# A change to a kernel

A Trainium2 kernel in Tile. Each change is traced through the code before it is run; then its result is given, and at the end why.

## The inputs

From the reference program:

~~~python
D_MODEL = 1024
BATCH = 1
SEQ = 256
DEPTH = 1
GRID_W = 64
DA_HEADS = 4
DA_HEAD_DIM = 64
DA_V_DIM = 2 * DA_HEAD_DIM
DA_WIDTH = DA_HEADS * DA_V_DIM
Q_BLOCK = 128
ROPE_THETA = 10000.0
NA_HEADS = 8
NA_HEAD_DIM = 64
NA_WIDTH = NA_HEADS * NA_HEAD_DIM
NA_KH_MAX = 8
NA_KW = 16
N_BRANCHES = 2
IN_COLS = 3 * DA_WIDTH + 3 * NA_WIDTH + N_BRANCHES * D_MODEL
IN_SPLITS = (DA_WIDTH, 2 * DA_WIDTH, 3 * DA_WIDTH,
             3 * DA_WIDTH + NA_WIDTH, 3 * DA_WIDTH + 2 * NA_WIDTH,
             3 * DA_WIDTH + 3 * NA_WIDTH)
N_EXPERTS = 32
TOP_K = 4
D_EXPERT = 1024
SWIGLU_ALPHA = 1.702
SWIGLU_LIMIT = 7.0
MOE_BLOCK = 256
LN_EPS = 1e-5
RMS_EPS = 1e-5
DEEPNORM_ALPHA = (2 * DEPTH) ** 0.25
DEEPNORM_BETA = (8 * DEPTH) ** -0.25
kernel_name = "hybrid_diffattn_natten_moe_deepnorm"
_drawn_inputs = setup_inputs
def setup_inputs(seed: int = 0) -> dict:
    key = jax.random.key(seed)
    ks = jax.random.split(key, 24)
    L = DEPTH
    f32 = jnp.float32
    def nrm(k, shape, s):
        return jax.random.normal(k, shape, f32) * s
    col_scale = jnp.concatenate([
        jnp.ones((2 * DA_WIDTH,), f32), jnp.full((DA_WIDTH,), DEEPNORM_BETA, f32),
        jnp.ones((2 * NA_WIDTH,), f32), jnp.full((NA_WIDTH,), DEEPNORM_BETA, f32),
        jnp.ones((N_BRANCHES * D_MODEL,), f32)])
    return {
        "x": nrm(ks[0], (BATCH, SEQ, D_MODEL), 1.0),
        "w_in": nrm(ks[1], (L, D_MODEL, IN_COLS), D_MODEL ** -0.5) * col_scale,
        "b_in": nrm(ks[2], (L, IN_COLS), 0.02),
        "lambda_q1": nrm(ks[3], (L, DA_HEAD_DIM), 0.1),
        "lambda_k1": nrm(ks[4], (L, DA_HEAD_DIM), 0.1),
        "lambda_q2": nrm(ks[5], (L, DA_HEAD_DIM), 0.1),
        "lambda_k2": nrm(ks[6], (L, DA_HEAD_DIM), 0.1),
        "subln_g": 1.0 + nrm(ks[7], (L, DA_V_DIM), 0.02),
        "rpb": nrm(ks[8], (L, NA_HEADS, 2 * NA_KH_MAX - 1, 2 * NA_KW - 1), 0.02),
        "w_branch_da": nrm(ks[9], (L, DA_WIDTH, D_MODEL), DA_WIDTH ** -0.5),
        "w_branch_na": nrm(ks[10], (L, NA_WIDTH, D_MODEL), NA_WIDTH ** -0.5),
        "w_out": nrm(ks[11], (L, D_MODEL, D_MODEL), D_MODEL ** -0.5) * DEEPNORM_BETA,
        "ln1_g": 1.0 + nrm(ks[12], (L, D_MODEL), 0.02),
        "ln1_b": nrm(ks[13], (L, D_MODEL), 0.02),
        "w_router": nrm(ks[14], (L, D_MODEL, N_EXPERTS), D_MODEL ** -0.5),
        "b_router": nrm(ks[15], (L, N_EXPERTS), 0.01),
        "w_mlp1": nrm(ks[16], (L, N_EXPERTS, D_MODEL, 2 * D_EXPERT), D_MODEL ** -0.5),
        "b_mlp1": nrm(ks[17], (L, N_EXPERTS, 2 * D_EXPERT), 0.02),
        "w_mlp2": nrm(ks[18], (L, N_EXPERTS, D_EXPERT, D_MODEL), D_EXPERT ** -0.5) * DEEPNORM_BETA,
        "b_mlp2": nrm(ks[19], (L, N_EXPERTS, D_MODEL), 0.02),
        "ln2_g": 1.0 + nrm(ks[20], (L, D_MODEL), 0.02),
        "ln2_b": nrm(ks[21], (L, D_MODEL), 0.02),
    }
def setup_inputs(seed=0):
    import zlib
    import numpy as np
    out = dict(_drawn_inputs(seed))
    spreads = {}
    factors = {'lambda_q1': 4.462,
     'lambda_k1': 3.372,
     'lambda_q2': 47.733,
     'subln_g': 4.156,
     'rpb': 48.772,
     'b_router': 3.014,
     'b_mlp1': 8.0,
     'b_mlp2': 6.504,
     'ln2_g': 8.718,
     'ln2_b': 8.107}
    for name, (base, spread) in spreads.items():
        noise = np.random.default_rng([zlib.crc32(name.encode()), seed]).standard_normal(out[name].shape)
        drawn = base * np.exp(spread * noise) if base else spread * noise
        out[name] = __import__('jax').numpy.asarray(drawn.astype(out[name].dtype))
    for name, factor in factors.items():
        out[name] = (out[name] * factor).astype(out[name].dtype)
    return out
~~~

## The kernel

This version passes the check below. Parts that the changes do not touch are left out, as marked.

~~~python
import math
from contextlib import ExitStack
import concourse.bass as bass
import concourse.tile as tile
from concourse import mybir
from concourse._compat import with_exitstack
from concourse.masks import make_identity
F32 = mybir.dt.float32
F32R = mybir.dt.float32r
I32 = mybir.dt.int32
AF = mybir.ActivationFunctionType
ALU = mybir.AluOpType
AX = mybir.AxisListType
T = 256
D = 1024
NE = 32
CAP = 62
SL = 2 * CAP
RING = 11
SPL = 4
PLAIN = {("m1", (0, 1)): 1, ("m1", (0, 3)): 1, ("m1", (1, 1)): 1, ("m1", (1, 3)): 1}
ALPHA = 2.0 ** 0.25
LN_EPS = 1e-5
LAM_INIT = 0.8 - 0.6 * math.exp(-0.3 * 0)
LIMIT = 7.0
SIG = 1.702
NEG = -1.0e30
@with_exitstack
def block_kernel(ctx: ExitStack, tc: tile.TileContext, x, xT, w_in, cols_in, b_v, lam_v,
# ... lines 30 to 32 left out
    keep = ctx.enter_context(tc.tile_pool(name="keep", bufs=1))
    ringp = ctx.enter_context(tc.tile_pool(name="ring", bufs=RING))
    splp = ctx.enter_context(tc.tile_pool(name="spl", bufs=SPL))
    big = ctx.enter_context(tc.tile_pool(name="big", bufs=1))
    pp = ctx.enter_context(tc.tile_pool(name="pp", bufs=1, space=bass.MemoryType.PSUM))
    def act(o, i, f=AF.Copy, **kw):
        return nc.scalar.activation(o, i, f, **kw)
    def tt(o, a, b, op):
        return nc.vector.tensor_tensor(out=o, in0=a, in1=b, op=op)
    def bc(src, parts=128):
        n = src.shape[-1]
        return bass.AP(tensor=src.tensor, offset=src.offset, ap=[[0, parts], [1, n]])
    chunks = []
    for g in range(10):
# ... lines 47 to 52 left out
    for s in range(4):
        chunks.append((w_out[s * 256:(s + 1) * 256, :].rearrange("(k p) c -> p k c", p=128), 2))
    N1 = len(chunks)
    def m1c(e, h):
        return [(w1[e, c * 256:(c + 1) * 256, h * 1024:(h + 1) * 1024].rearrange("(k p) c -> p k c", p=128), 2)
                for c in range(4)]
    def m2c(e, h):
        return [(w2[e, c * 512:(c + 1) * 512, h * 512:(h + 1) * 512].rearrange("(k p) c -> p k c", p=128), 4)
                for c in range(2)]
    seq = []
    for e in range(NE):
        a, b = [[("m1", e, h, c) for c in range(4)] for h in range(2)]
        c, d = [[("m2", e - 1, h, c) for c in range(2) if e] for h in range(2)]
        if e < NE - 1:
            seq += a + c + b + d
        else:
            seq += a + c[:1] + b + c[1:] + d + [("m2", e, h, c) for h in range(2) for c in range(2)]
    for kind, e, h, c in seq:
        chunks.append((m1c if kind == "m1" else m2c)(e, h)[c])
    NCH = len(chunks)
    ring = {}
    EXTRA = (N1, N1 + 1)
    queue = [i for i in range(NCH) if i not in EXTRA]
    def feed(pool=None, i=None, eng=nc.sync):
        if pool is None:
            if not queue:
                return
            i = queue.pop(0)
        src, k = chunks[i]
        t = (pool or ringp).tile([128, 2048], F32, name="extra" if pool else "ring")
        v = t.rearrange("p (k c) -> p k c", k=k)
        if i == 0:
            for j in range(4):
                eng.dma_start(v[:, j], src[:, j])
        else:
            eng.dma_start(v, src)
        ring[i] = t
    def refill(i):
        if i not in EXTRA:
            feed()
    def plain(i, u):
        return i == NCH - 1 and u == 0 or N1 + 1 < i < NCH - 1 and PLAIN.get((seq[i - N1][0], seq[i - N1][2:])) == u
    parts = {}
    def split_h(i, u):
        s = ring[i][:, u * 1024:(u + 1) * 1024]
        if plain(i, u):
            ws = (s,)
        else:
            ws = (splp.tile([128, 1024], F32R, name="wh"), splp.tile([128, 1024], F32R, name="wl"))
            for c in pieces(i):
                act(ws[0][:, c], s[:, c])
        k = chunks[i][1] // 2
        parts[i, u] = [w.rearrange("p (k c) -> p k c", k=k) for w in ws]
    def split_l(i, u):
        s = ring[i][:, u * 1024:(u + 1) * 1024]
        if not plain(i, u):
            h, l = [w.rearrange("p k c -> p (k c)") for w in parts[i, u]]
            for c in pieces(i):
                tt(l[:, c], s[:, c], h[:, c].bitcast(F32), ALU.subtract)
    def pieces(i):
        return [slice(0, 512), slice(512, 1024)] if i == 0 else [slice(None)]
    def split(i):
        if i < NCH and (i, 0) not in parts:
            for u in range(2):
                split_h(i, u)
                split_l(i, u)
    def wsplit(i):
        k = chunks[i][1] // 2
        p = [parts.pop((i, u)) for u in range(2)]
        return [lambda r, cols=slice(None), n=n: p[r // k][n][:, r % k, cols] for n in range(2)]
    def operand(i, r):
        k = chunks[i][1] // 2
        p = parts[i, r // k]
        return len(p) == 1, [w[:, r % k] for w in p]
    ident = keep.tile([128, 128], F32, name="ident")
    lstrict = keep.tile([128, 128], F32, name="lstrict")
    ones = keep.tile([128, 128], F32, name="ones")
    eps = keep.tile([128, 1], F32, name="eps")
    warm = keep.tile([128, 1], F32, name="warm")
    maskM = keep.tile([128, 2, NE], F32, name="maskM")
    gates = keep.tile([128, 2, NE], F32, name="gates")
    posm = keep.tile([128, 2, NE], F32, name="posm")
    most = keep.tile([1, 1], I32, name="most")
    wr = keep.tile([128, 8, NE], F32, name="wr")
    br = keep.tile([NE, 2], F32, name="br")
    make_identity(nc, ident)
    nc.vector.memset(ones, 1.0)
    nc.vector.memset(eps, LN_EPS)
# ... lines 141 to 143 left out
    def preload(f, after):
        act(warm[0:1], after, f, scale=0.0, bias=eps[0:1])
    def norm_stats(halves):
        st = keep.tile([128, 2, 6], F32, name="bnst", bufs=2)
        for h, v in enumerate(halves):
            nc.vector.bn_stats(out=st[:, h, :], in_=v)
        mv = keep.tile([128, 4], F32, name="bnmv", bufs=2)
        nc.vector.bn_aggr(out=mv[:, 0:2], in_=st)
        act(mv[:, 2:3], mv[:, 1:2], AF.Sqrt, bias=eps)
        nc.vector.reciprocal(out=mv[:, 3:4], in_=mv[:, 2:3])
        return mv
    def norm_apply(dst, src, mv, g, b):
        for h in range(2):
            nc.vector.scalar_tensor_tensor(out=dst[h], in0=src[h], scalar=mv[:, 0:1], in1=g[h],
                                           op0=ALU.subtract, op1=ALU.mult)
        for h in range(2):
            nc.vector.scalar_tensor_tensor(out=dst[h], in0=dst[h], scalar=mv[:, 3:4], in1=b[h],
                                           op0=ALU.mult, op1=ALU.add)
    def halves(v):
        return [v[:, h * 512:(h + 1) * 512] for h in range(2)]
    after = {}
    def at(key, f, *a):
        after.setdefault(key, []).append((f, a))
    def run_after(key):
        for f, a in after.pop(key, ()):
            f(*a)
    p1_scope = ctx.enter_context(ExitStack())
    p1 = p1_scope.enter_context(tc.tile_pool(name="p1", bufs=1))
    xTt = big.tile([128, 8, T], F32, name="xTt", tag="an")
    col = keep.tile([128, 57], F32, name="col")
    binT, gcol, g1col, b1col = col[:, 0:40], col[:, 40:41], col[:, 41:49], col[:, 49:57]
    cst = p1.tile([128, 2 * T + 64], F32, name="cst")
    cs = cst[:, 0:2 * T].rearrange("p (a t) -> p a t", a=2)
    msk = cst[:, 2 * T:]
    lamt = p1.tile([128, 4, 64], F32, name="lamt")
    def load_x(q):
        nc.scalar.dma_start(xTt[:, 2 * q:2 * q + 2],
                            xT[256 * q:256 * q + 256, :].rearrange("(k p) t -> p k t", p=128))
# ... lines 182 to 191 left out
    bv = [p1.tile([128, 1, 512], F32, name="bv", tag="nb", bufs=3) for j in range(2)]
    for j in range(2):
        nc.gpsimd.dma_start(bv[j][:, 0], bc(b_v[j]))
    XH = big.tile([128, 8, T], F32R, name="XH", tag="xh")
    XL = big.tile([128, 8, T], F32R, name="XL", tag="xl")
    for q in range(4):
        s = slice(2 * q, 2 * q + 2)
        act(XH[:, s], xTt[:, s])
        tt(XL[:, s], xTt[:, s], XH[:, s].bitcast(F32), ALU.subtract)
        if q == 0:
            split(0)
    nlam = p1.tile([128, 1], F32, name="nlam")
    lt = p1.tile([128, 2, 64], F32, name="lt")
    ls = p1.tile([128, 2], F32, name="ls")
    def neg_lam():
        tt(lt[:, 0], lamt[:, 0], lamt[:, 1], ALU.mult)
        tt(lt[:, 1], lamt[:, 2], lamt[:, 3], ALU.mult)
        nc.vector.tensor_reduce(out=ls, in_=lt, axis=AX.X, op=ALU.add)
        act(ls, ls, AF.Exp)
        tt(nlam, ls[:, 1:2], ls[:, 0:1], ALU.subtract)
        nc.vector.tensor_scalar(nlam, nlam, -LAM_INIT, None, op0=ALU.add)
        nc.vector.tensor_scalar(gcol, gcol, 1.0 - LAM_INIT, None, op0=ALU.mult)
    qk_da = big.tile([128, 8, T], F32, name="qk_da", tag="qkd")
    qk_na = big.tile([128, 8, T], F32, name="qk_na", tag="qkn")
    vt = [big.tile([128, 2, 512], F32, name=f"v{j}") for j in range(2)]
    pj = {}
    def proj_t(i):
        g, s = divmod(i, 2)
        wh, wl = wsplit(i)
        if s == 0:
            pj[g] = pp.tile([128, 4, T], F32, name="pj", bufs=2)
        for k in range(4):
            kk = s * 4 + k
            for c in range(4):
                cc = slice(c * 128, (c + 1) * 128)
                for j, (a, b) in enumerate(((wh, XH), (wl, XH), (wh, XL))):
                    nc.tensor.matmul(pj[g][:, c], lhsT=a(k, cc), rhs=b[:, kk],
                                     start=(kk == 0 and j == 0 and c % 2 == 0),
                                     stop=(kk == 7 and j == 2), skip_group_check=True)
    def proj_v(i):
        g, s = divmod(i, 2)
        wh, wl = wsplit(i)
        if s == 0:
            pj[g] = pp.tile([128, 2, 512], F32, name="pj", bufs=2)
        for k in range(4):
            kk = s * 4 + k
            for h in range(2):
                hh = slice(h * 128, (h + 1) * 128)
                for j, (a, b) in enumerate(((XH, wh), (XH, wl), (XL, wh))):
                    nc.tensor.matmul(pj[g][:, h], lhsT=a[:, kk, hh], rhs=b(k),
                                     start=(kk == 0 and j == 0), stop=(kk == 7 and j == 2),
                                     skip_group_check=True)
    def evac_t(g, dst, f=AF.Identity):
        for c in range(4):
            act(dst[:, c], pj[g][:, c], f, bias=binT[:, 4 * g + c:4 * g + c + 1])
    def rope(dst, g):
        cb = cs[:, 0:1].to_broadcast([128, 2, T])
        for u in range(2):
            qb = p1.tile([128, 2, T], F32, name="qb", tag="pr", bufs=2)
# ... lines 251 to 253 left out
            tm = p1.tile([128, 2, T], F32, name="tm", tag="w", bufs=2)
# ... lines 255 to 260 left out
    def evac_v(g, j):
        tt(vt[j], pj[g], bv[j].to_broadcast([128, 2, 512]), ALU.add)
    SC, W, WT = {}, {}, {}
    aTsq = big.tile([128, 2, 4, T], F32, name="aTsq", tag="nh")
    aT, sq = aTsq[:, 0], aTsq[:, 1]
    PV = {}
    def da_scores(h):
        for c in range(2):
            cc = slice(c * 64, (c + 1) * 64)
            SC[h, c] = pp.tile([128, 2, T], F32, name="sc", bufs=2)
            for q in range(2):
                nc.tensor.matmul(SC[h, c][:, q], lhsT=qk_da[cc, h, q * 128:(q + 1) * 128],
                                 rhs=qk_da[cc, 4 + h, :], start=True, stop=True)
    def da_softmax(h):
        pr = {}
        sms = {}
        for c in range(2):
            sc = SC.pop((h, c))
            sm = sms[c] = p1.tile([128, 4, 2], F32, name="sm", bufs=4)
            nc.vector.tensor_reduce(out=sm[:, 0], in_=sc, axis=AX.X, op=ALU.max)
            nc.vector.tensor_scalar(sm[:, 1], sm[:, 0], -0.125, None, op0=ALU.mult)
            pr[c] = p1.tile([128, 2, T], F32, name="pr", bufs=2)
# ... lines 283 to 286 left out
        W[h] = p1.tile([128, 2, T], F32, name="w", bufs=2)
# ... lines 288 to 292 left out
    def w_transpose(key):
        w = W.pop(key)
        tp = pp.tile([128, 2, T], F32, name="tp", bufs=1)
        for q in range(2):
            for k in range(2):
                nc.tensor.transpose(tp[:, k, q * 128:(q + 1) * 128], w[:, q, k * 128:(k + 1) * 128], ident)
        WT[key] = p1.tile([128, 2, T], F32, name="wt", bufs=2)
        act(WT[key], tp)
    def da_pv(h):
        wt = WT.pop(h)
        pv = pp.tile([128, T], F32, name="pv", bufs=1)
        for k in range(2):
            nc.tensor.matmul(pv, lhsT=vt[0][:, k, h * 128:(h + 1) * 128], rhs=wt[:, k],
                             start=(k == 0), stop=(k == 1))
        act(aT[:, h], pv)
        act(sq[:, h], aT[:, h], AF.Square)
    AA = big.tile([128, 2, 4, T], F32R, name="AA", tag="an")
    AH, AL = AA[:, 0], AA[:, 1]
    def da_norm(u):
        hh = slice(2 * u, 2 * u + 2)
        ms = pp.tile([128, 2, T], F32, name="tp", bufs=1)
        nc.tensor.matmul(ms, lhsT=ones, rhs=sq[:, hh], start=True, stop=True)
        rs = p1.tile([128, 2, T], F32, name="tm", tag="w", bufs=2)
        act(rs, ms, AF.Sqrt, scale=1.0 / 128.0, bias=eps)
        nc.vector.reciprocal(out=rs, in_=rs)
        nc.vector.scalar_tensor_tensor(out=rs, in0=aT[:, hh], scalar=gcol, in1=rs,
                                       op0=ALU.mult, op1=ALU.mult)
        act(AH[:, hh], rs)
        tt(AL[:, hh], rs, AH[:, hh].bitcast(F32), ALU.subtract)
    NB = {}
    def na_bias(h):
        NB[h] = p1.tile([128, 2, T], F32, name="nb", bufs=3)
        nc.gpsimd.dma_start(NB[h], rpbx[h].rearrange("(q p) k -> p q k", p=128))
        v = NB[h].rearrange("p q (r c) -> p (q r) c", c=64)
        nc.gpsimd.tensor_tensor(out=v, in0=v, in1=msk[:, None, :].to_broadcast([128, 8, 64]), op=ALU.add)
    def na_scores(h):
        rr = slice((h % 2) * 64, (h % 2) * 64 + 64)
        SC["n", h] = pp.tile([128, 2, T], F32, name="sc", bufs=2)
        for q in range(2):
            nc.tensor.matmul(SC["n", h][:, q], lhsT=qk_na[rr, h // 2, q * 128:(q + 1) * 128],
                             rhs=qk_na[rr, 4 + h // 2, :], start=True, stop=True)
    def na_softmax(h):
        sc = SC.pop(("n", h))
        nb = NB.pop(h)
        s = p1.tile([128, 2, T], F32, name="pr", bufs=2)
        nc.vector.scalar_tensor_tensor(out=s, in0=sc, scalar=0.125, in1=nb, op0=ALU.mult, op1=ALU.add)
        sm = p1.tile([128, 4, 2], F32, name="sm", bufs=4)
        nc.vector.tensor_reduce(out=sm[:, 0], in_=s, axis=AX.X, op=ALU.max)
        nc.vector.tensor_scalar(sm[:, 1], sm[:, 0], -1.0, None, op0=ALU.mult)
        w = p1.tile([128, 2, T], F32, name="w", bufs=2)
# ... lines 343 to 348 left out
    NN = []
    def na_alloc():
        n = big.tile([128, 2, 4, T], F32R, name="NN", tag="nh")
        NN.extend((n[:, 0], n[:, 1]))
    def na_pv(h):
        wt = WT.pop(("n", h))
        r = (h % 2) * 64
        if h % 2 == 0:
            PV["n"] = pp.tile([128, T], F32, name="pv", bufs=1)
        pv = PV["n"]
        for k in range(2):
            nc.tensor.matmul(pv[r:r + 64], lhsT=vt[1][:, k, h * 64:(h + 1) * 64], rhs=wt[:, k],
                             start=(k == 0), stop=(k == 1), skip_group_check=True)
        if h % 2 == 1:
            act(NN[0][:, h // 2], pv)
            tt(NN[1][:, h // 2], pv, NN[0][:, h // 2].bitcast(F32), ALU.subtract)
    G = {}
    YB = {}
    MT = {}
    def gate_alloc(n):
        G[n] = big.tile([128, 8, T], F32, name="gate" + n, tag={"a": "qkd", "b": "qkn"}[n])
    def gate(n, g, half, f):
        evac_t(g, G[n][:, 4 * half:4 * half + 4], f)
    def branch(i):
# ... lines 373 to 375 left out
        y = pp.tile([128, 4, T], F32, name="pj", bufs=2)
# ... lines 377 to 384 left out
    def gate_a(half):
        y = YB[half, 0]
        for u in range(2):
            g = slice(4 * half + 2 * u, 4 * half + 2 * u + 2)
            tt(G["a"][:, g], G["a"][:, g], y[:, 2 * u:2 * u + 2], ALU.mult)
    def merge(half):
        y = YB[half, 1]
        if half == 0:
            MT["h"] = big.tile([128, 8, T], F32R, name="MH", tag="xh")
            MT["l"] = big.tile([128, 8, T], F32R, name="ML", tag="xl")
        gb = G["b"]
        for u in range(2):
            g = slice(4 * half + 2 * u, 4 * half + 2 * u + 2)
            tt(gb[:, g], gb[:, g], y[:, 2 * u:2 * u + 2], ALU.mult)
            tt(gb[:, g], gb[:, g], G["a"][:, g], ALU.add)
            act(MT["h"][:, g], gb[:, g])
            tt(MT["l"][:, g], gb[:, g], MT["h"][:, g].bitcast(F32), ALU.subtract)
    OUT = {}
    def outproj(steps):
        ws = {s: wsplit(24 + s) for s in steps}
        if 0 in steps:
            for t in range(2):
                for h in range(2):
                    nm = ("sc", "sc", "tp", "pv")[2 * t + h]
                    OUT[t, h] = pp.tile([128, 512], F32, name=nm, bufs=2 if nm == "sc" else 1)
        for t in range(2):
            tk = slice(t * 128, (t + 1) * 128)
            for h in range(2):
                hs = slice(h * 512, (h + 1) * 512)
                for s in steps:
                    wh, wl = ws[s]
                    for k in range(2):
                        kk = 2 * s + k
                        for j, (a, b) in enumerate(((MT["h"], wh), (MT["h"], wl), (MT["l"], wh))):
                            nc.tensor.matmul(OUT[t, h], lhsT=a[:, kk, tk], rhs=b(k, hs),
                                             start=(kk == 0 and j == 0), stop=(kk == 7 and j == 2),
                                             skip_group_check=True)
    late = {}
    def late_loads():
        late["x"] = big.tile([128, 2, D], F32, name="xres", tag="an")
        nc.gpsimd.dma_start(late["x"], x.rearrange("(q p) d -> p q d", p=128))
        for nm, src in (("g", ln1_g), ("b", ln1_b)):
            late[nm] = big.tile([128, D], F32, name="ln" + nm, tag="v" + str(int(nm == "b")))
            nc.gpsimd.dma_start(late[nm], bc(src))
    def router_loads():
        nc.gpsimd.dma_start(wr, w_router.rearrange("(k p) e -> p k e", p=128))
        nc.gpsimd.dma_start(br[:, 0:1], b_router.rearrange("(e o) -> e o", o=1))
    def router_fold():
        p = pp.tile([128, 512], F32, name="tp", bufs=1)
        for k in range(8):
            nc.tensor.matmul(p[:NE, 0:1], lhsT=wr[:, k], rhs=b1col[:, k:k + 1], start=(k == 0), stop=(k == 7))
        tt(br[:, 1:2], br[:, 0:1], p[:NE, 0:1], ALU.add)
        tt(wr, wr, g1col.rearrange("p (k o) -> p k o", o=1).to_broadcast([128, 8, NE]), ALU.mult)
    at(2, rope, qk_da[:, 0:4], 0)
    at(5, neg_lam)
# ... lines 440 to 458 left out
    at(13, gate_alloc, "a")
    at(14, gate, "a", 6, 0, AF.Identity)
    at(16, gate, "a", 7, 1, AF.Identity)
    at(17, gate_alloc, "b")
    at(18, lambda: act(G["a"], G["a"], AF.Sigmoid))
# ... lines 464 to 473 left out
    for i in range(N1):
        if i + 1 < N1:
            split(i + 1)
        if i < 20:
            (proj_v if i // 2 in (2, 5) else proj_t)(i)
        elif i < 24:
            branch(i)
# ... lines 481 to 486 left out
        if i == 18:
            p1_scope.close()
            p2 = ctx.enter_context(tc.tile_pool(name="p2", bufs=1))
            extra_scope = ctx.enter_context(ExitStack())
            extra = extra_scope.enter_context(tc.tile_pool(name="extra", bufs=len(EXTRA)))
            for j in EXTRA:
                feed(extra, j, nc.gpsimd)
    fold = p2.tile([128, CAP], F32, name="fold")
    slot = p2.tile([128, 2, CAP], F32, name="slot")
    alid = p2.tile([128, 128], F32, name="alid")
    nc.gpsimd.iota(slot, pattern=[[0, 2], [1, CAP]], base=1, channel_multiplier=0,
                   allow_small_or_imprecise_dtypes=True)
    sel = p2.tile([128, 3, CAP], F32, name="sel", tag="P", bufs=2)
    for j in range(2):
# ... lines 501 to 505 left out
    nc.gpsimd.tensor_tensor(out=fold, in0=fold, in1=sel[:, 2], op=ALU.add)
    nc.gpsimd.tensor_scalar(alid, ident, ALPHA, None, op0=ALU.mult)
    order = ctx.enter_context(ExitStack())
    order.enter_context(tc.manual_schedule())
    xs1 = [big.tile([128, 2, D], F32R, name=f"x1{j}", tag=("qkd", "qkn")[j]) for j in range(2)]
    x1 = big.tile([128, 2, D], F32, name="x1", tag="nh")
    xn = late["x"]
    st = [keep.tile([128, 2, 6], F32, name="bnst", bufs=2) for t in range(2)]
    mv = [keep.tile([128, 4], F32, name="bnmv", bufs=2) for t in range(2)]
    def cut(h):
        return slice(h * 512, (h + 1) * 512)
    def residual(t, h):
        v = x1[:, t, cut(h)]
        nc.vector.scalar_tensor_tensor(out=v, in0=xn[:, t, cut(h)], scalar=ALPHA, in1=OUT[t, h],
                                       op0=ALU.mult, op1=ALU.add)
        nc.vector.bn_stats(out=st[t][:, h, :], in_=v)
    def normal(t):
        m = mv[t]
        nc.vector.bn_aggr(out=m[:, 0:2], in_=st[t])
        act(m[:, 2:3], m[:, 1:2], AF.Sqrt, bias=eps)
        nc.vector.reciprocal(out=m[:, 3:4], in_=m[:, 2:3])
        nc.vector.tensor_scalar(m[:, 2:3], m[:, 0:1], m[:, 3:4], -1.0, op0=ALU.mult, op1=ALU.mult)
        for h in range(2):
            act(xn[:, t, cut(h)], x1[:, t, cut(h)], AF.Identity, scale=m[:, 3:4], bias=m[:, 2:3])
    def affine(t, h, eng=nc.vector):
        v = x1[:, t, cut(h)]
        eng.tensor_tensor(out=v, in0=xn[:, t, cut(h)], in1=late["g"][:, cut(h)], op=ALU.mult)
        eng.tensor_tensor(out=v, in0=v, in1=late["b"][:, cut(h)], op=ALU.add)
    x1T = big.tile([128, 8, T], F32, name="x1T", tag="xh")
    lgs = {}
    def x1_high(t, h):
        act(xs1[0][:, t, cut(h)], x1[:, t, cut(h)])
    def x1_low(t, h):
        tt(xs1[1][:, t, cut(h)], x1[:, t, cut(h)], xs1[0][:, t, cut(h)].bitcast(F32), ALU.subtract)
    def turn(t):
        pt = pp.tile([128, 8, 128], F32, name="pj", bufs=2)
        for u in range(2):
            for k in range(4 * u, 4 * u + 4):
                nc.tensor.transpose(pt[:, k], xn[:, t, k * 128:(k + 1) * 128], ident)
            act(x1T[:, 4 * u:4 * u + 4, t * 128:(t + 1) * 128], pt[:, 4 * u:4 * u + 4])
    def logits(t):
        pl = pp.tile([128, 512], F32, name="sc", bufs=2)
        for k in range(8):
            nc.tensor.matmul(pl[:NE, 0:128], lhsT=wr[:, k], rhs=x1T[:, k, t * 128:(t + 1) * 128],
                             start=(k == 0), stop=(k == 7))
        lt_ = keep.tile([NE, 128], F32, name="lgT", bufs=2)
        act(lt_, pl[:NE, 0:128], AF.Identity, bias=br[:, 1:2])
        lgs[t] = pp.tile([128, 512], F32, name="sc", bufs=2)
        nc.tensor.transpose(lgs[t][:, 0:NE], lt_, ident[:NE, :NE])
    def choose(t):
        lg = keep.tile([128, NE], F32, name="lg", bufs=2)
        nc.vector.tensor_copy(lg, lgs[t][:, 0:NE])
        m8 = keep.tile([128, 8], F32, name="m8", bufs=2)
        nc.vector.max(out=m8, in_=lg)
        nm = keep.tile([128, 2], F32, name="nm", bufs=2)
        nc.vector.tensor_scalar(nm[:, 0:1], m8[:, 0:1], -1.0, None, op0=ALU.mult)
        nc.vector.memset(m8[:, 4:8], -3.0e38)
        lr = keep.tile([128, NE], F32, name="lr", bufs=2)
        nc.vector.match_replace(out=lr, in_to_replace=m8, in_values=lg, imm_value=-3.4e38)
        tt(maskM[:, t], lr, lg, ALU.not_equal)
        lgs[t] = lg, nm
    def place(t):
        pc = pp.tile([128, 512], F32, name=("tp", "pv")[t], bufs=1)
        if t == 1:
            nc.tensor.matmul(pc[:, 0:NE], lhsT=ones, rhs=maskM[:, 0], start=True, stop=False)
        nc.tensor.matmul(pc[:, 0:NE], lhsT=lstrict, rhs=maskM[:, t], start=(t == 0), stop=True)
        nc.vector.scalar_tensor_tensor(out=posm[:, t], in0=pc[:, 0:NE], scalar=1.0, in1=maskM[:, t],
                                       op0=ALU.add, op1=ALU.mult)
    def softmax_gates():
        for t in range(2):
            lg, nm = lgs[t]
            ex = keep.tile([128, NE], F32, name="ex", bufs=2)
            act(ex, lg, AF.Exp, bias=nm[:, 0:1])
            nc.vector.scalar_tensor_tensor(out=ex, in0=ex, scalar=1.0, in1=maskM[:, t], op0=ALU.mult,
                                           op1=ALU.mult, accum_out=nm[:, 1:2])
            nc.vector.reciprocal(out=nm[:, 1:2], in_=nm[:, 1:2])
            nc.vector.tensor_scalar(gates[:, t], ex, nm[:, 1:2], None, op0=ALU.mult)
            if t == 1:
                preload(AF.Sigmoid, ex[0:1, 0:1])
        pn = pp.tile([128, 512], F32, name="pv", bufs=1)
        for t in range(2):
            nc.tensor.matmul(pn[0:1, 0:NE], lhsT=ones[:, 0:1], rhs=maskM[:, t], start=(t == 0), stop=(t == 1))
        cmax = keep.tile([1, 1], F32, name="cmax")
        nc.vector.tensor_reduce(out=cmax, in_=pn[0:1, 0:NE], axis=AX.X, op=ALU.max)
        nc.vector.tensor_copy(most, cmax)
    P, XS, HP, HS, OP, AS, GT, GS = {}, {}, {}, {}, {}, {}, {}, {}
    def gather_alloc(g):
        P[g] = p2.tile([128, 2, 4, 2, CAP], F32R, name="P", bufs=2)
        for u in range(2):
            XS[2 * g + u] = big.tile([128, 8, 2, 2, CAP], F32R, name="XS", tag=("xl", "xh", "an")[(2 * g + u) % 3])
    def pick(g, d, ts=slice(0, 2)):
        v = posm[:, ts, 4 * g:4 * g + 4].rearrange("p t (e o) -> p t e o", o=1)
        n = slot[:, 0:1].rearrange("p o (u c) -> p o u c", u=1)
        shape = [128, v.shape[1], 4, CAP]
        tt(P[g][:, ts, :, d], n.to_broadcast(shape), v.to_broadcast(shape), ALU.is_equal)
    def gather_start(g):
        gather_alloc(g)
        for d in range(2):
            pick(g, d)
    def gather_mm(g, k):
        px = pp.tile([128, 2, 4, CAP], F32, name="pv" if g or k % 2 else "tp", bufs=1)
        for j in range(2):
            for t in range(2):
                nc.tensor.matmul(px[:, j], lhsT=xs1[j][:, t, k * 128:(k + 1) * 128], rhs=P[g][:, t, :, 0],
                                 start=(t == 0), stop=(t == 1))
        for u in range(2):
            o, i = XS[2 * g + u][:, k].rearrange("p e j c -> p j e c"), px[:, :, 2 * u:2 * u + 2]
            if g or u == 0:
                act(o, i)
            else:
                nc.vector.tensor_copy(o, i)
    def onehot(e):
        def src(t):
            return P[e // 4][:, t, e % 4].rearrange("p a b -> p (a b)").bitcast(F32)
        p = pp.tile([128, 2, 128], F32, name="pv", bufs=1)
        for t in range(2):
            nc.tensor.transpose(p[:SL, t], src(t), ident)
        GT[e] = p2b.tile([128, 2, 128], F32R, name="GT", bufs=2)
        act(GT[e][:SL], p[:SL])
        q = pp.tile([128, 2, 128], F32, name="pv", bufs=1)
        for t in range(2):
            nc.tensor.matmul(q[:SL, 0, 0:1], lhsT=src(t), rhs=gates[:, t, e:e + 1], start=(t == 0), stop=(t == 1))
        GS[e] = p2b.tile([128, 1], F32, name="GS", bufs=3)
        act(GS[e][:SL], q[:SL, 0, 0:1])
    def m1(i, e, h, c):
        if c == 0:
            HP[h] = [pp.tile([128, 512], F32, name="sc", bufs=2) for j in range(2)]
        xs = XS[e // 2]
        for k in range(2):
            kk = 2 * c + k
            st = xs[:, kk, e % 2].rearrange("p a b -> p (a b)")
            pl, ws = operand(i, k)
            if pl:
                st = st.bitcast(F32)
            for j in range(2):
                for n, w in enumerate(ws):
                    ins = nc.tensor.matmul(HP[h][j][:SL], lhsT=st, rhs=w[:, j * 512:(j + 1) * 512],
                                     start=(kk == 0 and n == 0), stop=(kk == 7 and n == len(ws) - 1),
                                     skip_group_check=True)
        refill(i)
        if c == 3:
            for j in range(2):
                act(HS[e, h][:SL, j], HP[h][j][:SL])
        return ins
    def hs_alloc(e, h):
        HS[e, h] = big.tile([128, 2, 512], F32, name="hs", tag=f"v{h}")
        nc.gpsimd.dma_start(HS[e, h][SL:SL + 1].rearrange("p a b -> p (a b)"),
                            b1[e:e + 1, h * 1024:(h + 1) * 1024])
    def activate(e, h):
        v = HS.pop((e, h)).rearrange("p a b -> p (a b)").rearrange("p (m q s) -> p m q s", m=4, s=2)
        p = pp.tile([128, 2, 4, CAP], F32, name="pv", bufs=1)
        for s in range(2):
            for m in range(4):
                nc.tensor.matmul(p[:, s, m], lhsT=v[:SL + 1, m, :, s], rhs=fold[:SL + 1], start=True, stop=True)
        def tmp(nm):
            return p2b.tile([128, 4, CAP], F32, name=nm, bufs=1)
        g, l, s = tmp("ag"), tmp("al"), tmp("as")
        nc.vector.tensor_scalar(g, p[:, 0], LIMIT, None, op0=ALU.min)
        nc.vector.tensor_scalar(l, p[:, 1], -LIMIT, LIMIT, op0=ALU.max, op1=ALU.min)
        act(s, g, AF.Sigmoid, scale=SIG)
        nc.vector.scalar_tensor_tensor(out=g, in0=l, scalar=1.0, in1=g, op0=ALU.add, op1=ALU.mult)
        tt(g, g, s, ALU.mult)
        if h == 0:
            AS[e] = p2b.tile([128, 8, 2, CAP], F32R, name="AS", bufs=2)
        a = AS[e][:, 4 * h:4 * h + 4]
        act(a[:, :, 0], g)
        tt(a[:, :, 1], g, a[:, :, 0].bitcast(F32), ALU.subtract)
        if (e, h) == (NE - 1, 1):
            preload(AF.Sqrt, s[0:1, 0, 0:1])
    def m2(i, e, h, c):
        if c == 0:
            last = e == NE - 1
            OP[h] = pp.tile([128, 512], F32, name="sc" if last else "tp", bufs=2 if last else 1)
        for k in range(4):
            m = 4 * c + k
            st = AS[e][:, m].rearrange("p a b -> p (a b)")
            pl, ws = operand(i, k)
            if pl:
                st = st.bitcast(F32)
            for n, w in enumerate(ws):
                nc.tensor.matmul(OP[h][:SL], lhsT=st, rhs=w, start=(m == 0 and n == 0),
                                 stop=(m == 7 and n == len(ws) - 1), skip_group_check=True)
        refill(i)
        if c == 1:
            gate_o(e, h)
    OHL = {}
    def gate_o(e, h):
        oh = p2b.tile([128, 512], F32R, name="oh", bufs=1)
        ol = p2b.tile([128, 512], F32R, name="ol", bufs=1)
        act(oh[:SL], OP[h][:SL], scale=GS[e][:SL])
        nc.vector.scalar_tensor_tensor(out=ol[:SL], in0=OP[h][:SL], scalar=GS[e][:SL], in1=oh[:SL].bitcast(F32),
                                       op0=ALU.mult, op1=ALU.subtract)
        OHL[e, h] = oh, ol
    def combine(e, h):
        for t in range(2):
            for w in OHL[e, h]:
                nc.tensor.matmul(Y[t][:, h], lhsT=GT[e][:SL, t], rhs=w[:SL], start=False, stop=False,
                                 skip_group_check=True)
    def y_init():
        b2t = p2b.tile([32, D], F32, name="b2t", tag="AS", bufs=2)
        nc.gpsimd.dma_start(b2t, b2)
        gT = p2b.tile([32, 2, 128], F32, name="gT", tag="as", bufs=1)
        p = pp.tile([32, 2, 128], F32, name="pv", bufs=1)
        for t in range(2):
            nc.tensor.transpose(p[:, t], gates[:, t], ident)
        act(gT, p)
        for t in range(2):
            for h in range(2):
                hs = slice(h * 512, (h + 1) * 512)
                nc.tensor.matmul(Y[t][:, h], lhsT=alid, rhs=x1[:, t, hs], start=True, stop=False,
                                 skip_group_check=True)
                nc.tensor.matmul(Y[t][:, h], lhsT=gT[:, t], rhs=b2t[:, hs], start=False, stop=False,
                                 skip_group_check=True)
    lnt = [None]
    def load_ln2():
        lnt[0] = big.tile([128, 2, D], F32, name="ln2", tag="nh")
        for j, src in enumerate((ln2_g, ln2_b)):
            nc.gpsimd.dma_start(lnt[0][:, j], bc(src))
    for e in range(NE):
        nx = e + 1 < NE
        at(("m1", e, 0, 0), hs_alloc, e, 0)
        at(("m1", e, 0, 1), hs_alloc, e, 1)
        at(("m1", e, 0, 2), onehot, e)
        at(("m1", e, 1, 1), activate, e, 0)
        at(("m1", e + 1, 0, 1) if nx else ("m2", e - 1, 0, 1), activate, e, 1)
        at(("m1", e + 1, 1, 0) if e + 1 < NE - 1 else ("m2", e, 0, 1) if nx else ("m2", e, 1, 1), combine, e, 0)
        at(("m1", e + 2, 0, 0) if e + 2 < NE else ("m2", e + 1, 0, 0) if nx else ("m2", e, 1, 1), combine, e, 1)
        g = e // 4 + 1
        if g < NE // 4:
            if e % 4 == 1:
                at(("m1", e, 0, 3), gather_start, g)
            if e % 4:
                for n, k in enumerate({1: (0, 1), 2: (2, 3, 4), 3: (5, 6, 7)}[e % 4]):
                    at(("m1", e, 1, n + 1), gather_mm, g, k)
    def y_late():
        with tc.issue_after(started.ins):
            y_init()
    at(("m1", 0, 0, 3), y_late)
    at(("m1", NE // 2, 0, 0), load_ln2)
    residual(0, 0)
    residual(0, 1)
    normal(0)
    affine(0, 0)
    residual(1, 0)
    affine(0, 1, nc.gpsimd)
    split_h(N1, 0)
    x1_high(0, 0)
    residual(1, 1)
    turn(0)
    normal(1)
    logits(0)
    split_l(N1, 0)
    affine(1, 0)
    turn(1)
    x1_high(0, 1)
    x1_high(1, 0)
    choose(0)
    place(0)
    x1_low(0, 0)
    gather_alloc(0)
    pick(0, 0, slice(0, 1))
    x1_low(1, 0)
    logits(1)
    split_h(N1, 1)
    choose(1)
    place(1)
    pick(0, 0, slice(1, 2))
    for k in range(2):
        gather_mm(0, k)
    split_l(N1, 1)
    affine(1, 1)
    x1_high(1, 1)
    for k in range(2, 4):
        gather_mm(0, k)
    x1_low(0, 1)
    x1_low(1, 1)
    pick(0, 1)
    split_h(N1 + 1, 0)
    split_l(N1 + 1, 0)
    split_h(N1 + 1, 1)
    split_l(N1 + 1, 1)
    extra_scope.close()
    p2b = ctx.enter_context(tc.tile_pool(name="p2b", bufs=1))
    started = m1(N1, *seq[0][1:])
    run_after(seq[0])
    for k in range(4, 8):
        gather_mm(0, k)
    preload(AF.Exp, mv[1][0:1, 2:3])
    softmax_gates()
    order.close()
    Y = [pp.tile([128, 2, 512], F32, name="pj", bufs=2) for t in range(2)]
    for j, (kind, e, h, c) in enumerate(seq):
        split(N1 + j + 1)
        if j:
            (m1 if kind == "m1" else m2)(N1 + j, e, h, c)
            run_after((kind, e, h, c))
    assert not after
    def rest(e, cols):
        for j in range(2):
            pos = p2b.tile([128, 128], F32, name="rpos", tag="as", bufs=1)
            nc.gpsimd.iota(pos, pattern=[[1, 128]], base=CAP + 1 + 128 * j, channel_multiplier=0,
                           allow_small_or_imprecise_dtypes=True)
            oh = p2b.tile([128, 2, 128], F32, name="roh", tag="ag", bufs=1)
            og = p2b.tile([128, 2, 128], F32, name="rog", tag="al", bufs=1)
            for t in range(2):
# ... lines 811 to 813 left out
            gt = p2b.tile([128, 2, 128], F32, name="rgt", tag="GT", bufs=2)
            p = pp.tile([128, 2, 128], F32, name="pv", bufs=1)
            for t in range(2):
                nc.tensor.transpose(p[:, t], og[:, t], ident)
            act(gt, p)
            xg = big.tile([128, 8, 128], F32, name="rxg", tag="xh")
            for u in range(2):
                p = pp.tile([128, 4, 128], F32, name="sc", bufs=2)
# ... lines 822 to 827 left out
            aT = p2b.tile([128, 8, 128], F32, name="raT", tag="AS", bufs=2)
            def load(src, q):
                w = []
                for u in range(2):
                    w.append(ringp.tile([128, 4, 512], F32, name="rw", tag="ring"))
                    nc.sync.dma_start(w[u], src[bass.ds(e, 1), u * 512:(u + 1) * 512, q * 512:(q + 1) * 512]
                                      .rearrange("o (k p) c -> p (o k) c", p=128))
                return w
            for q in range(4):
                w = load(w1, q)
                p = pp.tile([128, 512], F32, name="tp", bufs=1)
                for k in range(8):
                    nc.tensor.matmul(p, lhsT=xg[:, k], rhs=w[k // 4][:, k % 4], start=(k == 0), stop=(k == 7))
                hb = p2b.tile([128, 256, 2], F32, name="rh", tag="oh", bufs=1)
                src = b1[bass.ds(e, 1), q * 512:(q + 1) * 512]
                nc.sync.dma_start(hb.rearrange("p a b -> p (a b)"), src.to_broadcast([128, 512]))
                tt(hb, hb, p.rearrange("p (a b) -> p a b", b=2), ALU.add)
                g = p2b.tile([128, 2, 256], F32, name="rg", tag="ol", bufs=1)
                nc.vector.tensor_scalar(g[:, 0], hb[:, :, 0], LIMIT, None, op0=ALU.min)
                nc.vector.tensor_scalar(hb[:, :, 1], hb[:, :, 1], -LIMIT, LIMIT, op0=ALU.max, op1=ALU.min)
                act(g[:, 1], g[:, 0], AF.Sigmoid, scale=SIG)
                nc.vector.scalar_tensor_tensor(out=g[:, 0], in0=hb[:, :, 1], scalar=1.0, in1=g[:, 0],
                                               op0=ALU.add, op1=ALU.mult)
                tt(g[:, 0], g[:, 0], g[:, 1], ALU.mult)
                p = pp.tile([128, 2, 128], F32, name="pv", bufs=1)
                for u in range(2):
                    nc.tensor.transpose(p[:, u], g[:, 0, u * 128:(u + 1) * 128], ident)
                act(aT[:, 2 * q:2 * q + 2], p)
            for h in range(2):
                w = load(w2, h)
                p = pp.tile([128, 512], F32, name="tp", bufs=1)
                for k in range(8):
                    nc.tensor.matmul(p, lhsT=aT[:, k], rhs=w[k // 4][:, k % 4], start=(k == 0), stop=(k == 7))
                o = p2b.tile([128, 512], F32, name="ro", tag="oh", bufs=1)
                act(o, p)
                for t in range(2):
                    nc.tensor.matmul(Y[t][:, h], lhsT=gt[:, t], rhs=o, start=False, stop=False, skip_group_check=True)
    n_most = nc.values_load(most[0:1, 0:1], min_val=0, max_val=T)
    with tc.If(n_most > CAP):
        cols = p2.tile([128, 2, 2, NE + 1], F32, name="rcols", tag="P", bufs=2)
        nxt = p2.tile([128, 2, 2, NE + 1], F32, name="rnext", tag="P", bufs=2)
# ... lines 869 to 871 left out
        nc.vector.tensor_copy(cols[:, 1, :, 0:NE], gates)
        with tc.For_i(0, NE, 1) as er:
            rest(er, cols)
            nc.vector.tensor_copy(nxt[:, :, :, 0:NE], cols[:, :, :, 1:NE + 1])
            nc.vector.tensor_copy(cols, nxt)
    fin = big.tile([128, 2, D], F32, name="fin", tag="qkd")
# ... lines 878 to 883 left out
def layouts(inp):
# ... lines 885 to 916 left out
    r["consts"] = np.concatenate([np.concatenate([v, v]) for v in (cos, sin, m)], 1).astype(f)
    return r
def kernel(**inputs):
    import numpy as np
# ... lines 921 to 924 left out
    for name, v in layouts(inputs).items():
        v = np.ascontiguousarray(v)
        arrays[f"in_{name}_dram"] = v
        args.append(nc.dram_tensor(f"in_{name}_dram", v.shape, mybir.dt.from_np(v.dtype),
                                   kind="ExternalInput").ap())
    o = nc.dram_tensor("out_0_dram", (T, D), F32, kind="ExternalOutput").ap()
    with tile.TileContext(nc) as tc:
        block_kernel(tc, *args, o)
    r = run_bass_kernel_spmd(nc, [arrays], core_ids=[0])
    return r.results[0]["out_0_dram"].reshape(1, T, D)
~~~

## The check

Each version is built for the chip and then run in the instruction-level simulator with its race detector on. The run must end, and the outputs must be finite and agree with the reference within bounds. A version can fail by a data race, a semaphore race, a deadlock, NaN or inf, wrong values, a read of memory that it has not written, or a refusal by the build. The simulator fills memory that was never written with NaN and refuses most reads of bytes that still belong to an earlier tile. Tile gives a tile its slot at its first write; tiles of one tag take their slots in the order in which the code first writes them, while other ready work may be reordered; a deadlock over slots is found when the kernel is built.

## Change 1, to the kernel above

~~~diff
--- before.py
+++ after.py
@@ -91,7 +91,9 @@
         if i not in EXTRA:
             feed()
     def plain(i, u):
-        return i == NCH - 1 and u == 0 or N1 + 1 < i < NCH - 1 and PLAIN.get((seq[i - N1][0], seq[i - N1][2:])) == u
+        if i in EXTRA:
+            return True
+        return i == NCH - 1 and u == 0 or N1 + 3 < i < NCH - 1 and PLAIN.get((seq[i - N1][0], seq[i - N1][2:])) == u
     parts = {}
     def split_h(i, u):
         s = ring[i][:, u * 1024:(u + 1) * 1024]
@@ -524,9 +526,9 @@
         nc.vector.bn_aggr(out=m[:, 0:2], in_=st[t])
         act(m[:, 2:3], m[:, 1:2], AF.Sqrt, bias=eps)
         nc.vector.reciprocal(out=m[:, 3:4], in_=m[:, 2:3])
-        nc.vector.tensor_scalar(m[:, 2:3], m[:, 0:1], m[:, 3:4], -1.0, op0=ALU.mult, op1=ALU.mult)
         for h in range(2):
-            act(xn[:, t, cut(h)], x1[:, t, cut(h)], AF.Identity, scale=m[:, 3:4], bias=m[:, 2:3])
+            nc.vector.tensor_scalar(xn[:, t, cut(h)], x1[:, t, cut(h)], m[:, 0:1], m[:, 3:4],
+                                    op0=ALU.subtract, op1=ALU.mult)
     def affine(t, h, eng=nc.vector):
         v = x1[:, t, cut(h)]
         eng.tensor_tensor(out=v, in0=xn[:, t, cut(h)], in1=late["g"][:, cut(h)], op=ALU.mult)
@@ -538,34 +540,37 @@
     def x1_low(t, h):
         tt(xs1[1][:, t, cut(h)], x1[:, t, cut(h)], xs1[0][:, t, cut(h)].bitcast(F32), ALU.subtract)
     def turn(t):
-        pt = pp.tile([128, 8, 128], F32, name="pj", bufs=2)
+        pt = [pp.tile([128, 4, 128], F32, name="sc", bufs=2) for u in range(2)]
         for u in range(2):
-            for k in range(4 * u, 4 * u + 4):
-                nc.tensor.transpose(pt[:, k], xn[:, t, k * 128:(k + 1) * 128], ident)
-            act(x1T[:, 4 * u:4 * u + 4, t * 128:(t + 1) * 128], pt[:, 4 * u:4 * u + 4])
+            for k in range(4):
+                nc.tensor.transpose(pt[u][:, k], xn[:, t, (4 * u + k) * 128:(4 * u + k + 1) * 128], ident)
+            act(x1T[:, 4 * u:4 * u + 4, t * 128:(t + 1) * 128], pt[u])
     def logits(t):
-        pl = pp.tile([128, 512], F32, name="sc", bufs=2)
+        pl = pp.tile([128, 512], F32, name="tp", bufs=1)
         for k in range(8):
             nc.tensor.matmul(pl[:NE, 0:128], lhsT=wr[:, k], rhs=x1T[:, k, t * 128:(t + 1) * 128],
                              start=(k == 0), stop=(k == 7))
         lt_ = keep.tile([NE, 128], F32, name="lgT", bufs=2)
         act(lt_, pl[:NE, 0:128], AF.Identity, bias=br[:, 1:2])
-        lgs[t] = pp.tile([128, 512], F32, name="sc", bufs=2)
+        lgs[t] = pp.tile([128, 512], F32, name="pv", bufs=1)
         nc.tensor.transpose(lgs[t][:, 0:NE], lt_, ident[:NE, :NE])
     def choose(t):
+        pl = lgs[t][:, 0:NE]
+        m8 = keep.tile([128, 8], F32, name="m8", bufs=2)
+        nc.vector.max(out=m8, in_=pl)
+        nm = keep.tile([128, 2], F32, name="nm", bufs=2)
+        lr = keep.tile([128, NE], F32, name="lr", bufs=2)
+        top = keep.tile([128, 8], F32, name="top", bufs=2)
+        nc.vector.memset(top[:, 4:8], -3.0e38)
+        nc.vector.tensor_copy(top[:, 0:4], m8[:, 0:4])
+        nc.vector.match_replace(out=lr, in_to_replace=top, in_values=pl, imm_value=-3.4e38)
+        tt(maskM[:, t], lr, pl, ALU.not_equal)
         lg = keep.tile([128, NE], F32, name="lg", bufs=2)
-        nc.vector.tensor_copy(lg, lgs[t][:, 0:NE])
-        m8 = keep.tile([128, 8], F32, name="m8", bufs=2)
-        nc.vector.max(out=m8, in_=lg)
-        nm = keep.tile([128, 2], F32, name="nm", bufs=2)
+        nc.vector.tensor_copy(lg, pl)
         nc.vector.tensor_scalar(nm[:, 0:1], m8[:, 0:1], -1.0, None, op0=ALU.mult)
-        nc.vector.memset(m8[:, 4:8], -3.0e38)
-        lr = keep.tile([128, NE], F32, name="lr", bufs=2)
-        nc.vector.match_replace(out=lr, in_to_replace=m8, in_values=lg, imm_value=-3.4e38)
-        tt(maskM[:, t], lr, lg, ALU.not_equal)
         lgs[t] = lg, nm
     def place(t):
-        pc = pp.tile([128, 512], F32, name=("tp", "pv")[t], bufs=1)
+        pc = pp.tile([128, 512], F32, name="sc", bufs=2)
         if t == 1:
             nc.tensor.matmul(pc[:, 0:NE], lhsT=ones, rhs=maskM[:, 0], start=True, stop=False)
         nc.tensor.matmul(pc[:, 0:NE], lhsT=lstrict, rhs=maskM[:, t], start=(t == 0), stop=True)
@@ -721,6 +726,11 @@
         lnt[0] = big.tile([128, 2, D], F32, name="ln2", tag="nh")
         for j, src in enumerate((ln2_g, ln2_b)):
             nc.gpsimd.dma_start(lnt[0][:, j], bc(src))
+    def now(f, *a):
+        f(*a)
+    def later(f, *a):
+        with tc.issue_after(started.ins):
+            f(*a)
     for e in range(NE):
         nx = e + 1 < NE
         at(("m1", e, 0, 0), hs_alloc, e, 0)
@@ -733,14 +743,11 @@
         g = e // 4 + 1
         if g < NE // 4:
             if e % 4 == 1:
-                at(("m1", e, 0, 3), gather_start, g)
+                at(("m1", e, 0, 3), later if g == 1 else now, gather_start, g)
             if e % 4:
                 for n, k in enumerate({1: (0, 1), 2: (2, 3, 4), 3: (5, 6, 7)}[e % 4]):
                     at(("m1", e, 1, n + 1), gather_mm, g, k)
-    def y_late():
-        with tc.issue_after(started.ins):
-            y_init()
-    at(("m1", 0, 0, 3), y_late)
+    at(("m1", 0, 0, 3), later, y_init)
     at(("m1", NE // 2, 0, 0), load_ln2)
     residual(0, 0)
     residual(0, 1)
@@ -748,13 +755,12 @@
     affine(0, 0)
     residual(1, 0)
     affine(0, 1, nc.gpsimd)
-    split_h(N1, 0)
+    split_h(N1 + 2, 0)
     x1_high(0, 0)
     residual(1, 1)
     turn(0)
     normal(1)
     logits(0)
-    split_l(N1, 0)
     affine(1, 0)
     turn(1)
     x1_high(0, 1)
@@ -766,26 +772,27 @@
     pick(0, 0, slice(0, 1))
     x1_low(1, 0)
     logits(1)
-    split_h(N1, 1)
+    split_h(N1 + 2, 1)
     choose(1)
     place(1)
     pick(0, 0, slice(1, 2))
+    for i in EXTRA:
+        split(i)
     for k in range(2):
         gather_mm(0, k)
-    split_l(N1, 1)
+    split_l(N1 + 2, 0)
     affine(1, 1)
     x1_high(1, 1)
     for k in range(2, 4):
         gather_mm(0, k)
+    split_l(N1 + 2, 1)
     x1_low(0, 1)
     x1_low(1, 1)
     pick(0, 1)
-    split_h(N1 + 1, 0)
-    split_l(N1 + 1, 0)
-    split_h(N1 + 1, 1)
-    split_l(N1 + 1, 1)
-    extra_scope.close()
-    p2b = ctx.enter_context(tc.tile_pool(name="p2b", bufs=1))
+    split_h(N1 + 3, 0)
+    split_l(N1 + 3, 0)
+    split_h(N1 + 3, 1)
+    split_l(N1 + 3, 1)
     started = m1(N1, *seq[0][1:])
     run_after(seq[0])
     for k in range(4, 8):
@@ -798,6 +805,9 @@
         split(N1 + j + 1)
         if j:
             (m1 if kind == "m1" else m2)(N1 + j, e, h, c)
+            if N1 + j == EXTRA[-1]:
+                extra_scope.close()
+                p2b = ctx.enter_context(tc.tile_pool(name="p2b", bufs=1))
             run_after((kind, e, h, c))
     assert not after
     def rest(e, cols):
~~~

### Trace

**Step 1. Hunks in order.**
- H1 `plain`: both halves of chunks N1 and N1+1 (`EXTRA`) become plain; the PLAIN range starts above N1+3. Touches tags wh and wl (`SPL` = 4) and the `extra` tiles.
- H2 `normal`: xn is written by a VectorE `tensor_scalar` with two pointer scalars.
- H3 `turn`: two "sc" tiles [128,4,128] replace one "pj". `logits`: pl on "tp", `lgs[t]` on "pv".
- H4 `choose`: max, match_replace and not_equal read PSUM; new tile `top`.
- H5 `place`: pc on "sc".
- H6, H7: `now` and `later`; `gather_start(1)` and `y_init` go under `issue_after(started.ins)`.
- H8, H9: the early splits move to N1+2 and N1+3; `split(i)` for `EXTRA`; the close of `extra` and the opening of `p2b` leave the prologue.
- H10: that close and opening move into the loop at j = 1.

**Step 2. H1, H8, H9: the contents of `parts`.** N1 is 28 (`wsplit(24 + s)`, s up to 3). `seq` begins m1(0,0,0..3).
- Chunks 28 and 29: `ws = (s,)`, with no instruction. `m1` bitcasts `st` to F32 and multiplies by the F32 `extra` slice.
- Chunk 30 is key (0,2), absent from PLAIN.
- Chunk 31 is key (0,3), now excluded because `N1 + 3 < 31` is false, so both halves are split.

Loop trip j=0 calls `split(29)`, j=1 `split(30)` and j=2 `split(31)`. Each finds `(i, 0)` in `parts` and does nothing. Trip j=3 splits chunk 32, key (1,0), both halves. Each half that `operand` fetches has been set once, and every `split_l` follows its `split_h`.

Whether `ring[30]` and `ring[31]` are fed before the prologue depends on the refill in lines 481 to 486 and the priming in lines 182 to 191, both left out. The queue skips 28 and 29, so those two chunks are next after 27.

**Step 3. Do wh and wl slots run out?** The new holders are (30,0), (30,1), (31,0), (31,1): four wh and four wl tiles, against four slots per tag. The earlier holders belong to chunks up to 27. Their readers are the `outproj` matmuls, which depend on nothing in the prologue. The fifth pair (32,0) is written at j=3 and needs (30,0) freed by `m1(30)`, traced at j=2. `m1(30)` needs XS[0], complete after `gather_mm(0, 7)`, and HP[0]. None of these needs a wh slot, so no cycle forms.

**Step 4. H2.** The value is (x1 − mean) · rstd, the same as before. Both scalars are fp32 [128,1] slices of `mv`, meeting the same-dtype rule of the Trainium skill, "VectorE: DVE Perf Modes". `residual` reads xn before it is overwritten, a tracked access. `preload(AF.Exp, mv[1][0:1, 2:3])` now reads the Sqrt result, which is written and is scaled by 0.0.

**Step 5. H3, H5: PSUM slots by first write.** Each "sc" tile is at most 2048 bytes per partition. The total stays pj 4 + sc 2 + tp 1 + pv 1 = 8 banks.

Tag "sc" (2 slots), in order:
- OUT[0,0] and OUT[0,1] are freed by `residual(0, h)`.
- `turn(0)` pt[0] and pt[1] are freed by their `act`.
- `turn(1)` pt[0] and pt[1] likewise.
- pc(0) and pc(1) are freed by the `posm` write.
- HP[0][0] and HP[0][1] follow.

Tag "tp" (1 slot): OUT[1,0], freed by `residual(1, 0)`; pl(0), freed by `act(lt_, ...)`; pl(1); then px for k=0, 2, 4 and 6.

Tag "pv" (1 slot): OUT[1,1], freed by `residual(1, 1)`, which is traced before `logits(0)`; `lgs[0]`, last read by `tensor_copy(lg, pl)` in `choose(0)`; `lgs[1]` in `logits(1)`, after `choose(0)`; px k=1 after `choose(1)`, then px for k=3, 5 and 7.

Every release is traced ahead of the next first write, so program order is a valid schedule. `lgs[t] = lg, nm` replaces the PSUM handle, and `softmax_gates` reads only the SBUF copy.

**Step 6. Written-bits.** The Trainium skill, "PSUM — Partial Sum Buffer", states that a first matmul clears the bits of its whole bank on the quadrants that it writes. pl starts at k == 0. pc(0) has one matmul with start; pc(1) starts with the `ones` matmul. Each owns its bank. The four transposes of pt[u] fill disjoint columns, and nothing accumulates.

**Step 7. H4: operands.**
- `max` has one input, from PSUM, written by the transpose over [128, 0:32].
- `top[:, 4:8]` comes from the memset and `top[:, 0:4]` from the copy, so all eight columns are written before `match_replace`.
- `match_replace` takes `top` from SBUF and `pl` from PSUM. The same PSUM page allows VectorE one PSUM tensor input and exempts the match-replace pair's inputs from that count.
- `tt(maskM, lr, pl)` has one PSUM input.

m8 stays whole, and `nm[:, 0:1]` is minus the maximum as before. The mask marks the same four columns. Only VectorE reads this bank.

**Step 8. H10: lifetime of `extra` and `p2b`.** The readers of the `extra` tiles are now matmuls: `m1(N1)` in the prologue and `m1(N1 + 1)` at j=1. `extra_scope.close()` follows the second, as `N1 + j == EXTRA[-1]` holds at j=1.

Is `p2b` used before it is bound?
- `run_after(seq[0])` holds `hs_alloc(0, 0)`, which uses `big`.
- `gather_mm` uses `pp` and XS.
- `softmax_gates` uses `keep`.
- Key (m1,0,0,1) holds `hs_alloc(0, 1)`.

The first use is `onehot(0)` at j=2, after the binding; closures resolve the name when called. `Y` is on `pp`, opened earlier. `extra` is still the most recently opened pool when it closes.

`p2b` may take the bytes of `extra`. GT[0] is written from `p`, whose transposes are traced after `m1(29)`. The write of `b2t` is a GpSimd DMA with no data input. `issue_after(started.ins)` adds edges only for TensorE instructions, and `started` is the last matmul of chunk 28, not 29. The only thing ordering that DMA after the reads of chunk 29 is the pool's release of the `extra` tiles, which depends on all their accessors, those matmuls included. `b2t` gets its slot only after that release, so the order holds. Peak space is unchanged, since `extra` and `p2b` never coexist.

**Step 9. H6, H7.** `at` stores `(later, (gather_start, 1))`, called at e=1, after `started` is set. `gather_start` traces only VectorE `pick` instructions, so no TensorE edge is added and nothing new can block. P[1] comes on tag "P" after `sel` and P[0] and takes the slot that `sel` used, as before. `y_init` runs as in `y_late`. Its Y tiles take "pj", which `turn` no longer occupies.

**Step 10. Accuracy.** Chunks 28 and 29 use F32 matmuls on the unsplit weights and the hi/lo rows of XS, which `fold` later sums. HP[0] keeps `start` at kk == 0, n == 0 and `stop` at kk == 7, n == 1, now with two parts for chunk 31. The sum over kk 0 to 7 is complete.

**Step 11. Weighing.** No step found an unwritten read, a slot cycle, a broken accumulation or an illegal operand. The riskiest new access is the `b2t` DMA into space freed by `extra`. It is closed by `extra_scope.close()` standing after `m1(N1 + 1)`, with the release waiting on those matmuls. Next is `match_replace` from PSUM, which the operand rule admits. The forecast is a pass.

Verdict before the run: it passes the check (chance of passing: 77 in 100).

### Result

The version was refused by the build.

~~~text
ValueError: Not enough space for pool "p2b" with 17.09375 kb per partition, max_allocated=0 in MemoryType.SB. There was 17.0625 kb per partition left
  Pool allocated at kernel.py:810
  line 942, in kernel: block_kernel(tc, *args, o)
~~~

## Trying a fix

The message says that `p2b` asks for 17.09375 kb per partition and 17.0625 kb is left, so it is 32 bytes short. Counting `p2b` with its later shared tags gives GT 2048, GS 96, ag, al and as 3072, AS 8192, oh and ol 4096: 17504 bytes, exactly the request and untouched by the change. `extra` is already closed. What grew is `keep`: `top = keep.tile([128, 8], F32, name="top", bufs=2)` adds 2 × 32 = 64 bytes for the whole kernel. Without it 17.125 kb would be left. A repair has to take back at least 32 bytes. Putting `top` on the two 128-byte "ex" slots of `keep`, first used later in `softmax_gates`, takes back all 64 and keeps the separate candidate tile.

~~~diff
--- before.py
+++ after.py
@@ -561,5 +561,5 @@
         nm = keep.tile([128, 2], F32, name="nm", bufs=2)
         lr = keep.tile([128, NE], F32, name="lr", bufs=2)
-        top = keep.tile([128, 8], F32, name="top", bufs=2)
+        top = keep.tile([128, 8], F32, name="top", tag="ex", bufs=2)
         nc.vector.memset(top[:, 4:8], -3.0e38)
         nc.vector.tensor_copy(top[:, 0:4], m8[:, 0:4])
~~~

`keep` returns to its earlier size, leaving 17.125 kb for a pool of 17.09375 kb. The order on tag "ex" becomes top(0), top(1), ex(0), ex(1); each `top` is last read by its `match_replace`, before `softmax_gates`, so no cycle over the two slots should form. The remaining risk is a fault in the rearranged schedule or the PSUM operands, hidden until now because the build stopped at the pool. A pass is the likelier outcome. Chance of passing: 80 in 100.

The patched version passed the check.

The pass confirms that taking the 64 bytes back gives `p2b` room and that the shared "ex" slots let the kernel run and agree with the reference; the patched version was not run on a chip. The patch cures the fault for the check and keeps the whole change. It gives up nothing that the printed order used: `ex` follows `match_replace` through `lg` anyway. Reusing `m8` instead of `top` is another place, not run.

## Why change 1 failed

A pool must fit in the SBUF bytes left per partition when it opens, beside every pool still open; the refusal states the request and the room left. `keep` stays open to the end, so closing `extra` returns none of its bytes. Before the change the same pool opened with a margin of 32 bytes, and that margin alone protected these lines. A small tile with two slots was enough to overrun it.

On a chip. The build refuses this version, so no program exists and nothing reaches a chip.

The trace in hindsight. Step 8 went wrong: "Peak space is unchanged, since `extra` and `p2b` never coexist." It considered those two pools only. Step 1 listed "new tile `top`" without pool or bytes, Step 7 checked only that its columns are written, and Step 11 weighed no space fault. Slack was assumed.

The printed pools can be added up: ring 90112, spl 32768, big 57344, p2 9216, keep 5920 with `top`, p2b 17504, total 212864 bytes. The Trainium skill, "SBUF — State Buffer", gives about 208 KiB (212992 bytes) as usable. That leaves 128 bytes against an approximate limit, so 64 new bytes were an open risk. The sum alone does not prove the refusal: the message implies 160 bytes less room, which the printed lines do not explain.

Steps 5 and 7 hold on the points that decide the rest, the PSUM slots and the operands of `choose`; the patched version keeps those lines apart from the tag of `top`, and it passed.

To carry over. When a change makes a pool larger, however little, by a new tag, a larger tile or more `bufs`, add the live pools in bytes per partition (padded size × `bufs`, largest tile per tag) at its opening and at every later pool opening while it stays open. A total within a few hundred bytes of the approximate usable size leaves the build in doubt.
